# A change to a kernel

A Trainium2 kernel in raw Bass. Each change is traced through the code before it is run; then its result is given, and at the end why.

## The inputs

From the reference program:

~~~python
D_MODEL = 1024
BATCH = 1
SEQ = 512
DEPTH = 1
DEC_BATCH = 8
DEC_SEQ = 1
PAST_LEN = 4096
PAGE_SIZE = 128
HEAD_DIM = 64
W_MIX = D_MODEL
W_ATT = W_MIX // 2
W_MLSTM = W_MIX - W_ATT
H_ATT = W_ATT // HEAD_DIM
H_MLSTM = W_MLSTM // HEAD_DIM
DILATIONS = ((128, 1), (512, 4), (2048, 16))
MAX_WINDOW = 2048
ATT_BLOCK = 128
ROPE_THETA = 10000.0
CONV_W = 4
MLSTM_CHUNK = 64
PEER_HEADS = 8
PEER_NKEYS = 128
PEER_EXPERTS = PEER_NKEYS * PEER_NKEYS
PEER_DKEY = 256
PEER_TOPK = 16
PEER_BLOCK = 256
PROJ_SIZES = (W_ATT, W_ATT, W_ATT, 2 * W_MLSTM, W_MLSTM, 2 * H_MLSTM, W_MLSTM)
PROJ = sum(PROJ_SIZES)
EPS = 1e-6
NEG = -1e30
kernel_name = 'hymba_dilated_mlstm_peer_step'
_drawn_inputs = setup_inputs
def setup_inputs(seed: int = 0) -> dict:
    key = jax.random.key(seed)
    ks = jax.random.split(key, 24)
    f32 = jnp.float32
    def nrm(k, shape, scale):
        return scale * jax.random.normal(k, shape, f32)
    wb = min(MAX_WINDOW, PAST_LEN)
    forget_bias = jnp.linspace(3.0, 6.0, H_MLSTM, dtype=f32)
    b_gates = jnp.concatenate([nrm(ks[8], (DEPTH, H_MLSTM), 0.1),
                               forget_bias[None, :] + nrm(ks[9], (DEPTH, H_MLSTM), 0.1)], axis=-1)
    return {
        'x_prompt': nrm(ks[0], (BATCH, SEQ, D_MODEL), 1.0),
        'x_sample': nrm(ks[1], (DEC_BATCH, DEC_SEQ, D_MODEL), 1.0),
        'cache_attn_k': nrm(ks[2], (DEPTH, DEC_BATCH, wb, H_ATT, HEAD_DIM), 1.0),
        'cache_attn_v': nrm(ks[3], (DEPTH, DEC_BATCH, wb, H_ATT, HEAD_DIM), 1.0),
        'state_mlstm_C': nrm(ks[4], (DEPTH, DEC_BATCH, H_MLSTM, HEAD_DIM, HEAD_DIM), 0.1),
        'state_mlstm_n': nrm(ks[5], (DEPTH, DEC_BATCH, H_MLSTM, HEAD_DIM), 0.1),
        'state_mlstm_m': nrm(ks[6], (DEPTH, DEC_BATCH, H_MLSTM), 0.5),
        'state_mlstm_conv': nrm(ks[7], (DEPTH, DEC_BATCH, CONV_W - 1, 2 * W_MLSTM), 1.0),
        'norm1_g': 1.0 + nrm(ks[10], (DEPTH, D_MODEL), 0.02),
        'w_in': nrm(ks[11], (DEPTH, D_MODEL, PROJ), D_MODEL ** -0.5),
        'att_qnorm_g': 1.0 + nrm(ks[12], (DEPTH, HEAD_DIM), 0.02),
        'att_knorm_g': 1.0 + nrm(ks[13], (DEPTH, HEAD_DIM), 0.02),
        'b_gates': b_gates,
        'mlstm_conv_w': nrm(ks[14], (DEPTH, CONV_W, 2 * W_MLSTM), CONV_W ** -0.5),
        'mlstm_conv_b': nrm(ks[15], (DEPTH, 2 * W_MLSTM), 0.02),
        'mlstm_norm_g': 1.0 + nrm(ks[16], (DEPTH, W_MLSTM), 0.02),
        'w_out': nrm(ks[17], (DEPTH, W_MIX, D_MODEL), W_MIX ** -0.5),
        'norm2_g': 1.0 + nrm(ks[18], (DEPTH, D_MODEL), 0.02),
        'peer_w_query': nrm(ks[19], (DEPTH, D_MODEL, PEER_HEADS * PEER_DKEY), D_MODEL ** -0.5),
        'peer_qnorm_g': 1.0 + nrm(ks[20], (DEPTH, PEER_DKEY), 0.02),
        'peer_subkeys': nrm(ks[21], (DEPTH, PEER_HEADS, 2, PEER_NKEYS, PEER_DKEY // 2), (PEER_DKEY // 2) ** -0.5),
        'peer_u': nrm(ks[22], (DEPTH, PEER_EXPERTS, D_MODEL), D_MODEL ** -0.5),
        'peer_v': nrm(ks[23], (DEPTH, PEER_EXPERTS, D_MODEL), PEER_HEADS ** -0.5),
    }
def setup_inputs(seed=0):
    import zlib
    import numpy as np
    out = dict(_drawn_inputs(seed))
    spreads = {}
    factors = {'att_qnorm_g': 7.507,
     'att_knorm_g': 2.824,
     'mlstm_norm_g': 2.905,
     'norm2_g': 3.147,
     'peer_qnorm_g': 3.573}
    for name, (base, spread) in spreads.items():
        noise = np.random.default_rng([zlib.crc32(name.encode()), seed]).standard_normal(out[name].shape)
        drawn = base * np.exp(spread * noise) if base else spread * noise
        out[name] = jnp.asarray(drawn.astype(out[name].dtype))
    for name, factor in factors.items():
        out[name] = (out[name] * factor).astype(out[name].dtype)
    return out
~~~

## The kernel

This version passes the check below. Parts that the changes do not touch are left out, as marked.

~~~python
import math
import concourse.bass as bass
from concourse import mybir
F32 = mybir.dt.float32
BF16 = mybir.dt.bfloat16
U32 = mybir.dt.uint32
ALU = mybir.AluOpType
ACT = mybir.ActivationFunctionType
AX = mybir.AxisListType
P = 128
D = 1024
KT = D // P
SEQ = 512
DB = 8
NT = SEQ + DB
HALF = NT // 2
NPT = SEQ // P
NTT = NPT + 1
H = 8
DH = 64
WID = H * DH
CW = 4
TOPK = 16
NKEYS = 128
EPS = 1e-6
NEG = -1e30
LOWEST = -3.0e38
NCACHE = 2048
DIL = ((128, 1), (512, 4), (2048, 16))
GC = 4
# ... lines 31 to 39 stand in the diff
PRING = 4
RING = 5
NSC = 16
TROWS = 10
SSLOTS = DB * H * TOPK // P
XSLOTS = SSLOTS + EXTRA * H * TOPK // P
TSLOTS = XSLOTS + H * TOPK
BATCH = 4
# ... lines 48 to 55 stand in the diff
assert TILE_FIRST[NG] == TSLOTS and TSLOTS % BATCH == 0
WRING = 4
SEAM = NG - 2
EARLY_ROWS = 3
LAST_EVEN = (NG - 1) * GC - 1
UP_ROWS = 9
def paced(s):
    return max(0, KT * (NG - 2) * (s - UP_ROWS) // (TSLOTS - UP_ROWS) - 3)
COLT = 32
UPCOLS = (slice(0, DENSE), slice(DENSE, NT))
UPBANK = 512
ODD_ON_ACT = (1, 3, 7)
X_IN = (32, 16, 16, 16)
WARM = 10
AT_EXP = 21
AT_TABLES = 24
AT_GATES = 27
AT_WEIGH = 52
AT_EARLY = 55
# ... lines 75 to 104 left out
def psum_plan():
# ... lines 106 to 114 left out
    for n in range(0, len(att), 2):
        u += [("S", *at) for at in att[n + 2:n + 4]] + [("PT", *at) for at in att[n:n + 2]]
# ... lines 117 to 135 left out
    return {key: n for n, key in enumerate(u)}
def trunk_and_peer(nc, I, O):
# ... lines 138 to 164 left out
    def put(name, shape, dt, off):
        return nc.alloc_sbuf_tensor_at(name, shape, dt, offset=off)
    HT = KT * NT * 4
    a0 = base
    xT = put("xT", [P, KT, NT], F32, a0)
    hs0 = a0 + HT
    h_hi = put("h_hi", [P, KT, NT], BF16, hs0)
    h_lo = put("h_lo", [P, KT, NT], BF16, hs0 + HT // 2)
    ig, lf, fx, ax, lfm, cumB, nrow, mrow = [put(n, [H, NT], F32, hs0 + 2080 * k) for k, n in enumerate(
        ["ig", "lf", "fx", "ax", "lfm", "cumB", "nrow", "mrow"])]
    rates = put("rates", [H, GATED + SEQ], F32, hs0 + 2080 * 2)
    since, until = rates[:, 0:GATED], rates[:, GATED:GATED + SEQ]
    c0 = hs0 + HT
    tables = put("tables", [P, 4, GATED], BF16, c0)
    s_int = put("s_int", [DB * H, 3, TOPK], U32, c0 + 4160)
    s_lists = put("s_lists", [DB * H, 3, TOPK], F32, c0 + 4352)
    s_vrow, s_arow, s_gate = s_lists[:, 0, :].bitcast(U32), s_lists[:, 1, :].bitcast(U32), s_lists[:, 2, :]
    s_tmp = put("s_tmp", [DB * H, 2, TOPK], F32, c0 + 4672)
    s_who = put("s_who", [DB * H, 1], F32, c0 + 4800)
    s_junk = put("s_junk", [DB * H, DB], F32, c0 + 4864)
# ... lines 185 to 192 stand in the diff
    carried = put("carried", [P, H // 2, GATED], F32, c0)
    sSc = put("sSc", [P, 3, DB, H], F32, c0 + 6144)
    PTs = put("PTs", [P, 192], F32, c0 + 6912)
    dP = put("dP", [64, H], F32, c0 + 7680)
    Pd = put("Pd", [DB, H], F32, c0 + 7712)
    k0 = c0 + 4 * NT * 4
    const = put("const", [P, C_END], F32, k0)
    par = put("par", [P, P_END], F32, k0 + C_END * 4)
    s_acc = put("s_acc", [P, D], F32, k0 + 9216)
    ones = put("ones", [P, P], F32, k0 + (C_END + P_END + 1024) * 4)
    st = put("stats", [P, 384], F32, k0 + (C_END + P_END + 1024 + 128) * 4)
    e0 = k0 + (C_END + P_END + 1024 + 128 + 384) * 4
    token_eps, token_rms, token_eps1 = st[:, 328:333], st[:, 333:338], st[:, 338:343]
    final = st[:, 343:375]
    nv, na, ny = st[:, 192:232], st[:, 232:272], st[:, 272:312]
    ident = const[:, C_IDENT:C_IDENT + P]
    iota = const[:, C_IOTA:C_IOTA + P]
    column = const[:, C_COL:C_END].rearrange("p (b c) -> p b c", c=DB)
    maskt = const[:, C_MASK:C_MASK + SEQ]
    causal = const[:, C_CAUSAL:C_CAUSAL + P]
# ... lines 213 to 219 stand in the diff
    kT = put("kT", [P, 4, SEQ], F32, hs0)
    qrow = [put(f"qrow{b}", [P, WID], F32, hs0 + 8192 + 2048 * b) for b in range(3)]
    nM = [put(f"nM{h}", [P, SEQ], F32, B0 + 8320 + 2048 * h if h < 4 else hs0 + 2048 * (h - 4)) for h in range(H)]
    C0 = B0 + HT
    sqT = put("sqT", [P, KT, NT], F32, C0)
    mqkT = put("mqkT", [P, KT, NT], F32, C0)
    hraw = put("hraw", [P, NTT, WID], F32, C0)
    ht = put("ht", [P, WID], F32, C0 + 12288)
    SS = put("SS", [64, 385], F32, C0 + 14336)
    qg = [put(f"qg{b}", [P, 2, NT], F32, C0 + 4160 * b) for b in range(2)]
    qsq = [put(f"qsq{b}", [P, 2, NT], F32, C0 + 8320 + 4160 * b) for b in range(2)]
    kv = [put(f"kv{b}", [P, 3, WID], F32, C0 + 6144 * b) for b in range(2)]
    qks = [put("qks0", [DB, WID], F32, C0 + 12288)]
    D0 = C0 + HT
    qkT = put("qkT", [P, KT, NT], F32, D0)
    mixM = put("mixM", [P, 4, NT], F32, D0 + HT // 2)
    E0 = D0 + HT
    zq = put("zq", [P, NTT, WID], F32, E0)
    zk = put("zk", [P, NTT, WID], F32, E0 + 10240)
    qT = put("qT", [P, NPT, 4, P], F32, E0)
    mixA = put("mixA", [P, 4, NT], F32, B0)
    dtok = put("dtok", [DB, WID], F32, C0 + 14336)
    ktok = put("ktok", [P, NPT, WID], F32, E0 + 10240)
    dm = [put(f"dm{b}", [P, NPT, P], F32, at) for b, at in enumerate((C0 + 10240, E0 + 18432))]
    F0 = E0 + 20480
    zv = put("zv", [P, NTT, WID], F32, F0)
    Cst = put("Cst", [DH + 1, H, DH], F32, F0 + 4096)
    sgo = put("sgo", [P, NTT, WID], F32, F0 + 10240)
    skT = put("skT", [P, 2 * H, P], F32, F0 + 10240)
    mv1 = put("mv1", [P, NTT, H, DH + 1], F32, F0 + 20480)
    G0 = F0 + 20480 + 10400
# ... lines 251 to 257 left out
    msq, mtmp = [put(n, [P, NT], F32, G0 + 8192 + 2080 * k) for k, n in enumerate(["msq", "mtmp"])]
    Dd = [put(f"Dd{h}", [P, NPT, P], F32, (C0 if h < 4 else G0) + 2048 * (h % 4)) for h in range(H)]
    sdm = [put(f"sdm{b}", [P, NPT, P], F32, G0 + 8192 + 2048 * b) for b in range(4)]
    qs = [put(f"qs{b}", [P, GATED], F32, G0 + 16384 + 1536 * b) for b in range(2)]
    Cc = put("Cc", [P, NPT, H // 2, DH + 1], F32, E0)
# ... lines 263 to 270 left out
    kv.append(put("kv4", [P, 3, WID], F32, F0 + 14336))
# ... lines 272 to 276 left out
    assert X0 + 2048 <= nc.sbuf_usable_end, (X0 + 2048 - nc.sbuf_usable_end)
    vals = [put(f"vals{b}", [P, 2, TOPK], F32, E0 + 128 * b) for b in range(2)]
    ixs = [put(f"ixs{b}", [P, 2, TOPK], U32, E0 + 256 + 128 * b) for b in range(4)]
    CI = [put(f"CI{b}", [P, TOPK], U32, E0 + 768 + 64 * b) for b in range(2)]
    abu = put("abu", [P, 2, TOPK], U32, E0 + 896)
    abf = put("abf", [P, 2, TOPK], BF16, E0 + 1024)
    ranks16 = put("ranks16", [P, TOPK, TOPK], BF16, E0 + 1088)
    Ssb = [put(f"Ssb{b}", [P, 2, P], F32, G0 + 4096 + 1024 * b) for b in range(NSC)]
    msq2 = put("msq2", [P, NT], F32, E0 + 1600)
    msq8 = put("msq8", [1, DB, H], F32, E0 + 3712)
    hn = [put(f"hn{b}", [P, NT], F32, D0 + 8192 + 2080 * b) for b in range(4)]
    sq2T = put("sq2T", [P, KT, NT], F32, G0 + 3776)
    sq2sum = put("sq2sum", [P, NT], F32, E0 + 18048)
    qss = put("qss", [P, P], F32, E0 + 3968)
    rest = put("rest", [P, 2, P], F32, E0 + 4672)
    crest = put("crest", [P, TOPK * TOPK], F32, E0 + 5696)
    t_tmp = put("t_tmp", [P, 2, H * TOPK], F32, E0 + 5696)
    t_int = put("t_int", [P, 2, H * TOPK], U32, E0 + 6720)
    cand = put("cand", [P, TOPK, TOPK], F32, E0 + 6720)
    SC = put("SC", [P, NTT, P], F32, E0 + 7744)
    gt = put("gt", [P, NTT, P], F32, E0 + 10304)
    idx = put("idx", [P, NTT, 2, P], F32, E0 + 12864)
    M0 = F0 + 20480
    eq = [put(f"eq{b}", [P, 2, TOPK, TOPK], BF16, M0 + 1024 * b) for b in range(2)]
    ixf = put("ixf", [P, 2, TOPK], F32, M0 + 2048)
    picked = put("picked", [P, 2, TOPK, TOPK], F32, M0 + 2176)
    fold8 = put("fold8", [P, 2, 8, TOPK], F32, M0 + 4224)
    fold4 = put("fold4", [P, 2, 4, TOPK], F32, M0 + 5248)
    fold2 = put("fold2", [P, 2, 2, TOPK], F32, M0 + 5760)
    qz = put("qz", [P, 2, H, 64], F32, D0)
    qzsq = put("qzsq", [P, 2, 64], F32, D0 + 4096)
    u_raw = [put(f"u_raw{b}", [P, KT, GC * P], F32, W0 + 16384 * (1 - b)) for b in range(2)]
    u_hi = [put(f"u_hi{b}", [P, KT, GC * P], BF16, (F0, B0)[b]) for b in range(2)]
# ... lines 310 to 315 stand in the diff
    stage = [put(f"stage{b}", [P, NKEYS, TB], F32, T0 + 16384 * b) for b in range(2)]
    oneR = [put(f"oneR{b}", [P, 4, P, 2], BF16, T0 + 32768 + 2048 * b) for b in range(PRING)]
    assert T0 + 32768 + 2048 * PRING <= W0
# ... lines 319 to 331 stand in the diff
    x_acc = put("x_acc", [P, D], F32, B0)
    x_lists = put("x_lists", [P, 3, P], F32, T0 + 40960)
    x_vrow, x_arow, x_gate = x_lists[:, 0, :].bitcast(U32), x_lists[:, 1, :].bitcast(U32), x_lists[:, 2, :]
    assert T0 + 40960 + 1536 <= W0
    upair = [pa[:, 2 * b:2 * b + 2, :].rearrange("p f t -> p (f t)")[:, UPBANK - UPCOLS[0].stop:UPBANK + NT - UPCOLS[1].start]
             for b in range(2)]
    gbank = [pa[:, 4 + b, :] for b in range(4)]
    ybank = [pa[:, m, :] for m in range(KT)]
    d_qk = nc.dram_tensor("d_qk", (2, DB, WID), F32).ap()
    d_v = nc.dram_tensor("d_v", (DB, WID), F32).ap()
    d_q = nc.dram_tensor("d_q", (DB, WID), F32).ap()
    d_n = nc.dram_tensor("d_n", (H, SEQ), F32).ap()
    d_since = nc.dram_tensor("d_since", (H, GATED), F32).ap()
    d_g = nc.dram_tensor("d_g", (2, DB, H), F32).ap()
# ... lines 346 to 353 stand in the diff
        return [sem(n) for n in names.split()]
    x_in = [sem(f"x_in{k}") for k in range(KT // 2)]
    par_in, const_in, wg_in, cst_in = sems("par_in const_in wg_in cst_in")
    w_in = [sem(f"w_in{b}") for b in range(2)]
    kv_in = [sem(f"kv_in{b}") for b in range(5)]
    dve, act_o, pool_o = sems("dve_order act_order pool_order")
    ones_set, sq_done, h_done, head_squares, ax_done, ln_done, lf_done, m_done, enm_done = sems(
        "ones_set sq_done h_done head_squares ax_done ln_done lf_done m_done enm_done")
    conv_done, silu_done, kscaled, conv_out = sems("conv_done silu_done kscaled conv_out")
    rope_done, new_done, kp_out, vp_out, m_out = sems("rope_done new_done kp_out vp_out m_out")
    att_exp, att_inv, att_pv, att_out = sems(
        "att_exp att_inverse att_pv att_out")
    ml_diag, ml_exp, ml_wk, ml_norm = sems("ml_diag ml_exp ml_wk ml_norm")
    q_in = [sem(f"query_row_in{b}") for b in range(3)]
    n_in = [sem(f"row_maxima_in{half}") for half in range(2)]
    wa_made, wa_added = sems("attention_out_made attention_out_added")
    scr_g, scr_qk, scr_v = sems("scr_g scr_qk scr_v")
    sml_in, ss_in, h4_in, c_in = sems("sml_in ss_in h4_in c_in")
    k_used, s_neg, s_exp, s_prob, v_weighted, v_used = sems(
        "k_used s_neg s_exp s_prob v_weighted v_used")
    ms_ready, ms_exp, ms_made, ms_out, Cp_out = sems("ms_ready ms_exp ms_made ms_out Cp_out")
    sq2_done, h2_done, hn_done, hhi_done, hs_done, ms_rows = sems(
        "sq2_done h2_done hn_done hhi_done hs_done mean_square_rows")
    g_sub, g_exp, tb_done, tb_high = sems("g_sub g_exp tb_done tb_high")
    qz_zero, s_used, rank_steps, one_hot, looked = sems("qz_zero scores_used rank_steps one_hot_ranks looked_up")
    tb_made, tb_read, gl_one, gl_L, gl_mm, gl_ev = sems(
        "tb_made tb_read gl_one gl_L gl_mm gl_ev")
    g_stored, a_stored, as_stored = ([sem(f"{n}{b}") for b in range(2)] for n in ("g_stored", "a_stored", "as_stored"))
    u_in, v_in, early_in = ([sem(f"{n}{b}") for b in range(2)] for n in ("u_in", "v_in", "early_in"))
    early_steps, early_stored = sems("early_weighed_then_low early_stored")
    uhi_done, ulo_done, vhi_done, vlo_done = sems("uhi_done ulo_done vhi_done vlo_done")
    a_made, a_gelu, w_prod, whi_done, wlo_done, w_used, y_made, y_added = sems(
        "a_made a_gelu w_prod whi_done wlo_done w_used y_made y_added")
    s_steps, s_rows_set, s_moved, s_made, s_out = sems(
        "sample_steps sample_rows_set sample_lists_moved sample_made sample_out")
    t_weighed, t_added = sems("tile_weighed tile_added")
    gu_in, w_stored = ([sem(f"{n}{b}") for b in range(2)] for n in ("gates_up_in", "w_stored"))
    ww_in = [sem(f"w_in_again{b}") for b in range(WRING)]
    t_row_in = [sem(f"tile_row_in{b}") for b in range(TROWS)]
    t_dots_in = [sem(f"tile_dots_in{b}") for b in range(DOTS)]
# ... lines 394 to 400 stand in the diff
            self.eng, self.order, self.count = eng, order, {}
        def __call__(self, ins, signal=None):
            s = signal or self.order
            self.count[s.name] = self.count.get(s.name, 0) + 1
            ins.then_inc(s, 1)
            self.eng.wait_ge(s, self.count[s.name])
        def release(self, ins, key):
            release(ins, key)
            emptied(self.eng, key)
    ATT = [(i, h) for i in range(NPT) for h in range(H)]
    UNITS = [(h, i, P) for h in range(H) for i in range(NPT)] + [(H, NPT, DB * H)]
    TILE = [(P, H * TOPK)] * NPT + [(DB * H, TOPK)]
    LASTS = {"mqk0": ("mqk", 3, 1), "mqk1": ("mqk", 7, 1), "wo0": ("wo", 3, 1), "wo1": ("wo", 7, 1)}
    LASTS.update(q=("qk8",), k=("k", NPT - 1), v=("vm8",), mv=("mv", NPT - 1), mo=("mo", NPT - 1))
    LASTS.update({f"wq{g}": ("wq", 4 * g + 3, 1) for g in range(4)})
    def cache_slot(m):
        return (0, 1, 4)[m % 3] if m < DB else m % 4
    def cache_arrived(eng, m):
        loads = sum(cache_slot(n) == cache_slot(m) for n in range(m + 1))
# ... lines 420 to 426 left out
    with nc.allow_non_contiguous_dma(reason="a few hundred small elements of the decode batch"), block as blk:
        @blk.sync
        def _(sp):
# ... lines 430 to 435 left out
            def load_cache(m):
# ... lines 437 to 445 left out
                for g3, (_, dil) in enumerate(DIL):
# ... lines 447 to 472 left out
            sp.wait_ge(ms_made, 2)
            sp.dma_start(O["Cs"], Cs[:, :, :]).then_inc(ms_out, 16)
            sp.dma_start(O["ns"], sml[0:P:2, 256:320]).then_inc(ms_out, 16)
            sp.dma_start(O["ms"], sml[0:P:2, 320:321]).then_inc(ms_out, 16)
            for m in range(DB + 4, 2 * DB):
                load_cache(m)
            sp.wait_ge(v_used, DB)
            sp.wait_ge(n_in[0], 64)
            for n in range(7, len(WGROUPS)):
                load_weights(n)
                if n == 9:
                    sp.dma_start(skT[:, :, :], I["sk"]).then_inc(const_in, 16)
            def load_u(g):
                if g >= 2:
                    sp.wait_ge(ulo_done, 4 * (g - 1))
                sp.dma_start(u_raw[g % 2][:, :, :].rearrange("p k e -> p (k e)"), I["uT"][g]).then_inc(u_in[g % 2], 16)
            def store_activations(g):
                if g < SEAM:
                    sp.wait_ge(a_gelu, GC * (g + 1))
# ... lines 492 to 498 stand in the diff
                if g >= EARLY + 2:
                    sp.wait_ge(w_prod, GC * (g - EARLY - 1))
                sp.dma_start(g_up[g % 2][:, :, :, :], d_gate[:, :, GC * g:GC * (g + 1), :].rearrange(
                    "a p e t -> p a e t")).then_inc(gu_in[g % 2], 16)
            def store_w(g):
                sp.wait_ge(wlo_done, GC * (g - EARLY + 1))
                sp.dma_start(d_w[g], w_up[g % 2][:, :, :, :].rearrange("p x c t -> p (x c t)")
                             ).then_inc(w_stored[g % 2], 16)
            def store_gates(n):
                sp.wait_ge(gl_ev, min((n + 1) * QUADS, NQUADS))
                sp.dma_start(d_gate[n], stage[n % 2][:, :, :]).then_inc(g_stored[n % 2], 16)
            def load_v(j):
                if j >= 2:
                    sp.wait_ge(vlo_done, 4 * (j - 1))
                sp.dma_start(v_raw[j % 2][:, :, :].rearrange("p c d -> p (c d)"), I["v"][j]).then_inc(v_in[j % 2], 16)
            def load_early(e):
                if e >= 2:
                    sp.wait_ge(early_steps, 2 * (e - 1))
                if e >= 3:
                    sp.wait_ge(early_stored, 16 * (e - 2))
                sp.wait_ge(a_stored[e % 2], 16 * (e // 2 + 1))
                sp.dma_start(g_early[e % 3][:, :, :, :], d_gate[:, :, GC * e:GC * (e + 1), :].rearrange(
                    "a p e t -> p a e t")).then_inc(early_in[e % 2], 16)
                sp.dma_start(a_early[e % 2][:, :, :], d_act[e]).then_inc(early_in[e % 2], 16)
            def store_early(e):
                sp.wait_ge(early_steps, 2 * (e + 1))
                sp.dma_start(d_w[e], w_early[e % 3][:, :, :, :].rearrange("p x c t -> p (x c t)")
                             ).then_inc(early_stored, 16)
            def load_w(j):
                if j >= WRING:
                    sp.wait_ge(w_used, KT * (j - WRING + 1))
                if j >= EARLY:
                    sp.wait_ge(w_stored[j % 2], 16 * ((j - EARLY) // 2 + 1))
                sp.dma_start(w_hl[j % WRING][:, :, :, :].rearrange("p x c t -> p (x c t)"), d_w[j]
                             ).then_inc(ww_in[j % WRING], 16)
            arrived(sp, LASTS["wq2"])
            load_u(0)
            arrived(sp, LASTS["wq3"])
            load_u(1)
            for n in range(NKEYS):
                if n % GC == 1 and n // GC + 2 < NG:
                    load_u(n // GC + 2)
                if n % GC == GC - 1 and n // GC < SEAM:
                    store_activations(n // GC)
                if n in (SEAM * GC, SEAM * GC + 1):
                    store_activations(n - SEAM * GC + SEAM)
                for pair in gate_pairs_at(n):
                    if pair % (QUADS // 2) == QUADS // 2 - 1 or pair == NPAIRS - 1:
# ... lines 547 to 553 stand in the diff
                    load_gates_up(EARLY + 1)
                e = early_at(n, 3)
                if e is not None:
                    if e + 2 < EARLY:
                        load_early(e + 2)
                    store_early(e)
                if n == AT_V:
                    sp.wait_ge(early_stored, 16 * EARLY)
                    load_v(0)
                    load_w(0)
                if n % GC == 1 and n // GC + 1 >= EARLY + 2 and n // GC + 1 < NG:
                    load_gates_up(n // GC + 1)
                if n % GC == 2 and EARLY <= n // GC - 1 < SEAM:
                    store_w(n // GC - 1)
                if n == NKEYS - GC - 2:
                    sp.wait_ge(ulo_done, 4 * (NG - 1))
                    load_v(1)
            sp.wait_ge(a_made, made_at(NKEYS - 1))
            load_w(1)
            for j in range(2, NG):
# ... lines 574 to 582 left out
        def _(pool):
# ... lines 584 to 621 left out
            for half in range(2):
                for t in range(2):
                    pool.dma_start(sml[half:P:2, t * DH:(t + 1) * DH],
                                   d_qk[t].rearrange("b (h d) -> (b h) d", h=H)).then_inc(sml_in, 16)
                for t in range(2):
                    pool.dma_start(sml[half:P:2, 160 + t:161 + t],
# ... lines 628 to 691 left out
            pool.memset(qss[:, :], 0.0)
            pool.memset(qz[:, :, :, :], 0.0).then_inc(qz_zero, 1)
            for s, v in ((m_out, 16), (vp_out, VP_OUT), (kp_out, KP_OUT), (Cp_out, CP_OUT), (ms_out, MS_OUT)):
                pool.wait_ge(s, v)
            for u, (h, i, r) in enumerate(UNITS):
                P4 = lambda x: x.then_inc(pool_o, 1)
                pool.wait_ge(one_hot, u + 1)
                P4(pool.tensor_copy(ixf[0:r, :, :], ixs[u % 4][0:r, :, :]))
                pool.wait_ge(pool_o, SQUARES + 5 * u + 1)
                P4(pool.tensor_tensor(picked[0:r], eq[u % 2][0:r], ixf[0:r, :, :].unsqueeze(3).to_broadcast(
                    [r, 2, TOPK, TOPK]), ALU.mult))
                for n, (src, dst) in enumerate(((picked, fold8), (fold8, fold4), (fold4, fold2))):
                    w = 8 >> n
                    pool.wait_ge(pool_o, SQUARES + 5 * u + 2 + n)
                    P4(pool.tensor_tensor(dst[0:r], src[0:r, :, 0:w, :], src[0:r, :, w:2 * w, :], ALU.add))
                pool.wait_ge(pool_o, SQUARES + 5 * u + 5)
                pool.tensor_tensor(idx[0:r, i, :, (h % H) * TOPK:(h % H + 1) * TOPK], fold2[0:r, :, 0, :],
                                   fold2[0:r, :, 1, :], ALU.add).then_inc(looked, 1)
                pool.wait_ge(looked, u + 1)
# ... lines 711 to 722 stand in the diff
                    pool.wait_ge(t_weighed, b - DOTS + 1)
                pool.indirect_dma_start(t_dots[:, s:s + 1], None, d_acts, bass.IndirectOffsetOnAxis(
                    ap=t_arow[:, s:s + 1], axis=0)).then_inc(t_dots_in[b % DOTS], 16)
            def slot_row(s):
                if s >= TROWS:
                    pool.wait_ge(t_added, s - TROWS + 1)
                pool.indirect_dma_start(trow[s % TROWS][:, :], None, v_rows, bass.IndirectOffsetOnAxis(
                    ap=t_vrow[:, s:s + 1], axis=0)).then_inc(t_row_in[s % TROWS], 16)
            pool.wait_ge(s_moved, MOVED)
            pool.wait_ge(a_gelu, kept_at(SEAM, 0))
            for s in range(EARLY_ROWS):
                slot_row(s)
            for b in range(2):
                pool.wait_ge(as_stored[b], 16 * (NG // 2))
                pool.wait_ge(a_stored[b], 16 * (EARLY // 2))
            for s in range(LEAD + EARLY_ROWS):
                slot_dot(s)
            pool.wait_ge(a_gelu, made_at(LAST_EVEN))
            slot_row(EARLY_ROWS)
# ... lines 742 to 748 left out
            for s in range(UP_ROWS, TSLOTS):
# ... lines 750 to 752 left out
                if s + LEAD < TSLOTS:
                    slot_dot(s + LEAD)
        @blk.scalar
        def _(act):
# ... lines 757 to 805 left out
            for n, key in enumerate((("sq",), ("sk",))):
# ... lines 807 to 841 left out
            for n, (i, h) in enumerate(ATT):
# ... lines 843 to 906 left out
            def gelu(n):
                g, c = n // GC, n % GC
                act.wait_ge(a_made, made_at(n))
                if c == 0 and g >= 2:
                    if g - 2 < EARLY:
                        act.wait_ge(a_stored[g % 2], 16 * (g // 2))
# ... lines 913 to 915 left out
                cols = slice(0, NT if g < SEAM else DENSE)
                A(act_f[g % 2][:, c, cols], upair[n % 2][:, cols], ACT.Gelu).then_inc(a_gelu, 1)
            def gelu_kept(g):
                act.wait_ge(w_prod, GC * (g - 1 - EARLY))
                act.wait_ge(as_stored[g % 2], 16 * (g // 2))
                for c in range(GC):
                    act.wait_ge(a_made, kept_at(g, c))
                    A(act_f[g % 2][:, c, DENSE:NT], gbank[c][:, 0:KEPT], ACT.Gelu).then_inc(a_gelu, 1)
            def evacuate(q):
                n = q // QUADS
                if q % QUADS == 0 and n >= 2:
                    act.wait_ge(g_stored[n % 2], 16 * (n // 2))
                act.wait_ge(gl_mm, q + 1)
                at = 4 * (q % QUADS)
                A(stage[n % 2][:, :, at:at + 4], gbank[q % 4].rearrange("p (t e) -> p e t", t=4), ACT.Copy
# ... lines 931 to 937 left out
            def w_high_up(i):
# ... lines 939 to 942 left out
                A(w_up[g % 2][:, 0, c, :], w_f[i % 2][:, :], ACT.Copy).then_inc(whi_done, 1)
            def weighed_high(e):
                act.wait_ge(early_steps, 2 * e + 1)
                A(w_early[e % 3][:, 0, :, :], a_early[e % 2][:, :, :], ACT.Copy).then_inc(act_o, 1)
# ... lines 947 to 966 left out
            for n in range(NKEYS):
# ... lines 968 to 970 left out
                if n % GC == GC - 1 and n // GC + 2 < NG:
# ... lines 972 to 988 left out
            act.wait_ge(ulo_done, 4 * NG)
            for j in range(1, NG):
                v_high(j)
        @blk.vector
        def _(v):
# ... lines 994 to 1030 left out
            for n, dst in enumerate((ig, fx)):
                for f in range(2):
                    at = COLT * (2 * n + f)
                    t = slice(f * HALF, (f + 1) * HALF)
                    ins = tt(dst[:, t], bk[at:at + H, 0:HALF], rstd[at:at + H, t], ALU.mult)
# ... lines 1036 to 1193 left out
            for n, (i, h) in enumerate(ATT):
# ... lines 1195 to 1234 left out
            def heads_out(pair):
# ... lines 1236 to 1243 left out
                for x, h in enumerate(hs):
# ... lines 1245 to 1323 left out
            at = {}
            def step(name, ins):
                at[name] = len(at) + 1
                ins.then_inc(rank_steps, 1)
            def after(name):
                v.wait_ge(rank_steps, at[name])
# ... lines 1330 to 1471 left out
            for i in range(NTT):
                r, n = TILE[i]
                after(("total", i))
                step(("share", i), v.reciprocal(nv[0:r, i * H:i * H + n // TOPK], nv[0:r, i * H:i * H + n // TOPK]))
            for i in range(NTT):
                after(("share", i))
# ... lines 1478 to 1489 left out
            sdo(v.tensor_copy(t_gate[:, XSLOTS:TSLOTS], gt[:, NPT - 1, :]))
            sdo(v.tensor_tensor_reduce(t_tmp[:, 1, :], ident, iota, 1.0, float(EXTRA), ALU.mult, ALU.add, t_who[:, :]))
            sdo(ts(t_tmp[:, 0, :], second, float(KEPT), t_who[:, :], ALU.mult, ALU.add))
            sdo(stt(t_arow[:, XSLOTS:TSLOTS], first, float(KEPT * P), t_tmp[:, 0, :], ALU.mult, ALU.add))
# ... lines 1494 to 1499 left out
            sdo(stt(t_vrow[:, XSLOTS:TSLOTS], second, float(GC), t_tmp[:, 0, :], ALU.mult, ALU.add))
# ... lines 1501 to 1503 left out
            sdo(ts(t_who[tail, :], t_who[tail, :], -float(P), None, ALU.add))
            sdo(ts(t_tmp[tail, 0, :], second, float(KEPT), t_who[tail, :], ALU.mult, ALU.add))
# ... lines 1506 to 1513 left out
            sdo(v.tensor_reduce(xsel[:, :], ident.rearrange("p (h t) -> p t h", t=EXTRA), AX.X, ALU.add))
# ... lines 1515 to 1517 left out
            sdo(ts(s_who[:, :], s_who[:, :], float(EXTRA + P), None, ALU.add))
# ... lines 1519 to 1527 left out
            sdo(v.tensor_copy(seld2[0:n64, :], seld))
            sdo(v.tensor_copy(t_gate[0:n64, 0:SSLOTS], s_gate[:, 0:SSLOTS]))
            sdo(v.tensor_copy(t_arow[0:n64, 0:SSLOTS], s_arow[:, 0:SSLOTS]))
            sdo(v.tensor_copy(t_vrow[0:n64, 0:SSLOTS], s_vrow[:, 0:SSLOTS]), s_rows_set)
# ... lines 1532 to 1546 left out
                    "p (q t) -> p q t", q=4).unsqueeze(2).to_broadcast([P, 4, P, 2])
                tt(oneL[u % 2][:, :, :, :], keys, each(0), ALU.is_equal).then_inc(gl_one, 1)
                if u >= PRING:
                    v.wait_ge(gl_mm, 2 * (u - PRING + 1))
                tt(oneR[u % PRING][:, :, :, :], keys, each(1), ALU.is_equal)
                v.wait_ge(gl_one, u + 1)
                for part in range(2):
                    tt(gateL[u % PRING][:, part, :, :, :], oneL[u % 2][:, :, :, :], each(2 + part), ALU.mult
                       ).then_inc(gl_L, 1)
            def v_low(g, s):
                v.wait_ge(vhi_done, g * GC + s + 1)
                if g >= 2 and s == 0:
                    v.wait_ge(w_used, KT * (g - 1))
                tt(v_lo[g % 2][:, s, :], v_raw[g % 2][:, s, :], v_hi[g % 2][:, s, :], ALU.subtract).then_inc(vlo_done, 1)
            def weigh_up(i):
                g, c = EARLY + i // GC, i % GC
                v.wait_ge(a_gelu, made_at(EARLY * GC + i))
                if c == 0:
                    v.wait_ge(gu_in[g % 2], 16 * ((g - EARLY) // 2 + 1))
# ... lines 1566 to 1572 stand in the diff
                v.wait_ge(whi_done, i + 1)
                tt(w_up[g % 2][:, 1, c, :], w_f[i % 2][:, :], w_up[g % 2][:, 0, c, :], ALU.subtract).then_inc(wlo_done, 1)
            def weigh_early(e):
                v.wait_ge(early_in[e % 2], 32 * (e // 2 + 1))
                split = lambda x: x.rearrange("p c (a t) -> p c a t", a=NBLK)
                tt(split(a_early[e % 2][:, :, :]), split(a_early[e % 2][:, :, :]),
                   g_early[e % 3][:, :, :, :].rearrange("p a c t -> p c a t"), ALU.mult).then_inc(early_steps, 1)
            def early_rest(e):
                v.wait_ge(act_o, len(ODD_ON_ACT) + 2 + e + 1)
                tt(w_early[e % 3][:, 1, :, :], a_early[e % 2][:, :, :], w_early[e % 3][:, 0, :, :], ALU.subtract
                   ).then_inc(early_steps, 1)
            def slot_row(s):
                if s % BATCH == 0:
                    b = s // BATCH
                    v.wait_ge(t_dots_in[b % DOTS], 16 * BATCH * (b // DOTS + 1))
                    if s == 0:
                        v.wait_ge(s_moved, MOVED)
                    sdo(tt(t_wts[:, s:s + BATCH], t_dots[:, s:s + BATCH], t_gate[:, s:s + BATCH], ALU.mult), t_weighed)
                v.wait_ge(t_row_in[s % TROWS], 16 * (s // TROWS + 1))
                acc = s_acc if s < SSLOTS else x_acc if s < XSLOTS else t_acc
                if s in (0, SSLOTS, XSLOTS):
# ... lines 1594 to 1601 left out
            for n in range(6 * GC, NKEYS):
                if n // GC + 1 < NG - 1:
                    u_low(n // GC + 1, n % GC)
                if n == SEAM * GC:
                    for s in range(4):
                        u_low(NG - 1, s)
# ... lines 1608 to 1610 left out
                if i == 1:
                    v.wait_ge(s_moved, MOVED)
# ... lines 1613 to 1630 left out
            for j in range(2, NG):
# ... lines 1632 to 1642 left out
        def _(pe):
            def product(dst, pairs, key=None, each=None):
                for n, (l, r) in enumerate(pairs):
# ... lines 1646 to 1657 left out
            def gates(k):
                pe.wait_ge(h_done, k + 1)
                for n in range(2):
                    for f in range(2):
                        at = COLT * (2 * n + f)
                        mm = pe.matmul(bk[at:at + H, 0:HALF], wg[:, k, n * H:(n + 1) * H], hT[:, k, halves[f]],
# ... lines 1664 to 1686 left out
            for n, src in enumerate((msq, rstd)):
# ... lines 1688 to 1694 left out
            def sample_pair(key, first, second):
                wa, wb = weights_arrived(pe, first), weights_arrived(pe, second)
                bk = claim(pe, key)
                for k in range(KT):
                    for at, w in ((0, wa), (COLT, wb)):
                        mm = pe.matmul(bk[at:at + DB, :], hT[:, k, SEQ:NT], w[:, k, :],
# ... lines 1701 to 1711 left out
            for n, key in enumerate((("sq",), ("sk",))):
# ... lines 1713 to 1718 left out
            for x, src in enumerate((arow, enm, until)):
# ... lines 1720 to 1763 left out
            def values(n):
                (i, h), at = ATT[n], slice(ATT[n][1] // 2 * P, (ATT[n][1] // 2 + 1) * P)
# ... lines 1766 to 1769 left out
                for j in range(i + 1):
                    for x in range(2):
                        mm = pe.matmul(acc[i % 2][DH * x:DH * (x + 1), at], zv[:, j, (h + x) * DH:(h + x + 1) * DH],
# ... lines 1773 to 1793 left out
            for n, (i, h) in enumerate(ATT):
# ... lines 1795 to 1833 left out
            def numerators(pair):
# ... lines 1835 to 1841 left out
                for i in range(NPT):
                    out = slice(i * (DH + 1), (i + 1) * (DH + 1))
                    for x, h in enumerate(hs):
                        mm = pe.matmul(bks[x][:, out], sdm[h % 4][:, i, :], mv1[:, i, h, :], start=True, stop=(i == 0))
                    for x, h in enumerate(hs):
# ... lines 1847 to 1945 left out
            def up(n):
# ... lines 1947 to 1951 left out
                for k in range(KT):
                    for x, (w, hs) in enumerate(((u_hi, h_hi), (u_hi, h_lo), (u_lo, h_hi))):
# ... lines 1954 to 1959 left out
            def up_kept(g):
                pe.wait_ge(ulo_done, g * 4 + 4)
                pe.wait_ge(gl_ev, NQUADS)
                for c in range(GC):
                    if g > SEAM:
                        pe.wait_ge(a_gelu, kept_at(SEAM, c))
                    for k in range(KT):
                        for x, (w, hs) in enumerate(((u_hi, h_hi), (u_hi, h_lo), (u_lo, h_hi))):
# ... lines 1968 to 1970 left out
            def transposed_tables():
                pe.wait_ge(looked, len(UNITS))
                for i in range(NPT - 1):
                    pe.wait_ge(tb_done, i + 1)
                    for x, src in enumerate((idx[:, i, 0, :], idx[:, i, 1, :], gt[:, i, :])):
# ... lines 1976 to 2008 left out
            for g in range(NG):
                pe.wait_ge(vlo_done, g * GC + GC)
                if g < SEAM:
                    pe.wait_ge(ww_in[g % WRING], 16 * (g // WRING + 1))
                    wt = w_hl[g % WRING]
                else:
                    pe.wait_ge(wlo_done, LATE_KEYS)
                    wt = w_up[g % 2]
                for m in ((4, 5, 6, 7, 0, 1, 2, 3) if g == 0 else range(KT)):
                    if g == 0 and m in (0, 2):
                        pe.wait_ge(a_gelu, made_at(NKEYS - 2 + m // 2))
                    for c in range(GC):
                        for x, (w, z) in enumerate(((v_hi, 0), (v_hi, 1), (v_lo, 0))):
                            mm = pe.matmul(ybank[m][:, 0:DENSE], w[g % 2][:, c, m * P:(m + 1) * P], wt[:, z, c, 0:DENSE],
                                           start=(g == 0 and c == 0 and x == 0),
                                           stop=(g == NG - 1 and c == GC - 1 and x == 2))
                    if g == NG - 1:
                        pe.wait_ge(t_added, TSLOTS)
                        product(ybank[m][:, DENSE:GATED], [(x_acc[:, m * P:(m + 1) * P], xsel[:, :])])
                        turn(ybank[m][:, GATED:SEQ], t_acc[:, m * P:(m + 1) * P], P).then_inc(y_made, 1)
                    else:
                        mm.then_inc(w_used, 1)
                    if g == NG - 1 and m == 3:
                        pe.wait_ge(y_added, 1)
                        for k in range(KT):
                            mm = product(ybank[0][:, k * DB:(k + 1) * DB], [(s_acc[:, k * P:(k + 1) * P], seld2[:, :])])
                        mm.then_inc(s_made, 1)
def constants():
# ... lines 2037 to 2049 left out
    for at, fn in ((C_COS, np.cos), (C_SIN, np.sin)):
        t = fn(ang.astype(np.float64)).astype(np.float32).reshape(NTT, P, 32)
        c[:, at:at + 160] = t.transpose(1, 0, 2).reshape(P, 160)
# ... lines 2053 to 2059 left out
def kernel(x_prompt, x_sample, cache_attn_k, cache_attn_v, state_mlstm_C, state_mlstm_n, state_mlstm_m,
# ... lines 2061 to 2072 left out
    at = dict(q=0, k=WID, v=2 * WID, mqk0=3 * WID, mqk1=4 * WID, mv=5 * WID, mo=6 * WID + 16)
    wo, wq = np.asarray(w_out)[0], np.asarray(peer_w_query)[0]
    groups = []
    for g in WGROUPS:
        if g in at:
            groups.append(w[:, at[g]:at[g] + 512])
# ... lines 2079 to 2095 left out
    ins = dict(
# ... lines 2097 to 2105 left out
        uT=A(np.asarray(peer_u)[0].reshape(NG, GC * P, KT, P).transpose(0, 3, 2, 1).reshape(NG, P, KT * GC * P)),
        v=A(np.asarray(peer_v)[0].reshape(NG, GC, P, D).transpose(0, 2, 1, 3).reshape(NG, P, GC * D)),
# ... lines 2108 to 2115 left out
    I = {n: nc.dram_tensor(f"in_{n}", a.shape, mb.dt.from_np(a.dtype), kind="ExternalInput").ap() for n, a in ins.items()}
    O = {n: nc.dram_tensor(f"out_{n}", s, F32, kind="ExternalOutput").ap() for n, s in outs.items()}
# ... lines 2118 to 2130 left out
~~~

## The check

Each version is built for the chip and then run in the instruction-level simulator with its race detector on. The run must end, and the outputs must be finite and agree with the reference within bounds. A version can fail by a data race, a semaphore race, a deadlock, NaN or inf, wrong values, a read of memory that it has not written, or a refusal by the build. The simulator fills memory that was never written with NaN and refuses most reads of bytes that still belong to an earlier tile. The race detector takes semaphore waits and drains, with what follows from them, as order. Queue order serves between TensorE's matmuls and transposes, except in the row-tile case below; on another engine it does not order a compute instruction's write after an earlier compute instruction's read, whatever the distance. It also counts as data races, when nothing orders them, two engines on one PSUM bank and 32-partition quadrant, reads included; two matmuls from different row tiles of one tiling mode into one bank and quadrant; and two Pool instructions in which different Q7 cores both read or both write the same 16 partitions, the cores being counted from each operand's start partition. A wait on an engine's compute instruction covers its earlier compute instructions. Most reads of SBUF or PSUM bytes last written under another tensor's name are refused, padding included.

## Change 1, to the kernel above

~~~diff
--- before.py
+++ after.py
@@ -31,9 +31,10 @@
 NG = NKEYS // GC
 TB = 32
 GATED = SEQ - P
-EXTRA = 16
+EXTRA = 32
 DENSE = GATED - EXTRA
-NBLK = GATED // TB
+NBLK = -(-DENSE // TB)
+WEIGHED = NBLK * TB
 QUADS = TB // 4
 NQUADS = DENSE // 4
 NPAIRS = NQUADS // 2
@@ -48,8 +49,8 @@
 LEAD = 6
 DOTS = 4
 KEPT = EXTRA + P + DB
-HALVES = P // (EXTRA * H)
-assert HALVES * EXTRA * H == P
+SHARES = P // EXTRA
+assert SHARES * EXTRA == P
 EARLY = 14
 LATE_KEYS = (NG - EARLY) * GC
 TILE_FIRST = [max(0, j - 1) * TSLOTS // (NG - 1) for j in range(NG + 1)]
@@ -185,8 +186,6 @@
     t_lists = put("t_lists", [P, 3, TSLOTS], F32, c0 + 4928)
     t_vrow, t_arow, t_gate = t_lists[:, 0, :].bitcast(U32), t_lists[:, 1, :].bitcast(U32), t_lists[:, 2, :]
     t_dots, t_wts = [put(n, [P, TSLOTS], F32, c0 + 4928 + 4 * TSLOTS * (3 + k)) for k, n in enumerate(["t_dots", "t_wts"])]
-    t_who = put("t_who", [P, 1], F32, c0 + 4928 + 20 * TSLOTS)
-    xsel = put("xsel", [P, EXTRA], F32, c0 + 8064)
     ones_row = put("ones_row", [H, SEQ], F32, c0)
     arow = put("arow", [H, SEQ], F32, c0 + 2048)
     enm = put("enm", [H, SEQ], F32, c0 + 4096)
@@ -213,7 +212,6 @@
     cosT = const[:, C_COS:C_SIN].rearrange("p (i r) -> p i r", r=32)
     sinT = const[:, C_SIN:C_SEL].rearrange("p (i r) -> p i r", r=32)
     seld = const[0:64, C_SEL:C_SELH]
-    seld2 = put("seld2", [P, DB], F32, c0 + 8000)
     selh = const[0:64, C_SELH:C_COL]
     B0 = e0
     hT = put("hT", [P, KT, NT], F32, B0)
@@ -310,6 +308,9 @@
     u_lo = [put(f"u_lo{b}", [P, KT, GC * P], BF16, (D0 + 8192, B0 + 8192)[b]) for b in range(2)]
     act_f = [put(f"act_f{b}", [P, GC, NT], F32, C0 + 8320 * b) for b in range(2)]
     keys2 = put("keys2", [P, P, 2], BF16, D0)
+    xsel = put("xsel", [P, EXTRA], F32, D0 + 512)
+    seld2 = put("seld2", [P, DB], F32, D0 + 640)
+    t_who = put("t_who", [P, 1], F32, D0 + 672)
     gateL = [put(f"gateL{b}", [P, 2, 4, P, 2], BF16, E0 + 4096 * b) for b in range(PRING)]
     oneL = [put(f"oneL{b}", [P, 4, P, 2], BF16, E0 + 16384 + 2048 * b) for b in range(2)]
     T0 = F0 + 8192
@@ -319,13 +320,13 @@
     v_raw = [put(f"v_raw{b}", [P, GC, D], F32, (T0, W0 + 16384)[b]) for b in range(2)]
     v_hi = [put(f"v_hi{b}", [P, GC, D], BF16, (T0 + 16384, W0)[b]) for b in range(2)]
     v_lo = [put(f"v_lo{b}", [P, GC, D], BF16, (T0 + 24576, W0 + 8192)[b]) for b in range(2)]
-    a_early = [put(f"a_early{b}", [P, GC, GATED], F32, T0 + 6144 * b) for b in range(2)]
+    a_early = [put(f"a_early{b}", [P, GC, WEIGHED], F32, T0 + 6144 * b) for b in range(2)]
     g_early = [put(f"g_early{b}", [P, NBLK, GC, TB], F32, T0 + 12288 + 6144 * b) for b in range(3)]
-    w_early = [put(f"w_early{b}", [P, 2, GC, GATED], BF16, T0 + 12288 + 6144 * b) for b in range(3)]
-    w_hl = [put(f"w_hl{b}", [P, 2, GC, GATED], BF16, at) for b, at in enumerate((E0 + 12288, F0, E0, E0 + 6144))]
-    w_f = [put(f"w_f{b}", [P, GATED], F32, T0 + 38912 + 1536 * b) for b in range(2)]
+    w_early = [put(f"w_early{b}", [P, 2, GC, WEIGHED], BF16, T0 + 12288 + 6144 * b) for b in range(3)]
+    w_hl = [put(f"w_hl{b}", [P, 2, GC, WEIGHED], BF16, at) for b, at in enumerate((E0 + 12288, F0, E0, E0 + 6144))]
+    w_f = [put(f"w_f{b}", [P, WEIGHED], F32, T0 + 38912 + 1536 * b) for b in range(2)]
     g_up = [put(f"g_up{b}", [P, NBLK, GC, TB], F32, E0 + 6144 * b) for b in range(2)]
-    w_up = [put(f"w_up{b}", [P, 2, GC, GATED], BF16, (D0 + 1024, T0 + 32768)[b]) for b in range(2)]
+    w_up = [put(f"w_up{b}", [P, 2, GC, WEIGHED], BF16, (D0 + 1024, T0 + 32768)[b]) for b in range(2)]
     trow = [put(f"trow{b}", [P, D], F32, at) for b, at in enumerate(
         [c0, k0 + 1024, k0 + 5120, D0 + 8192, D0 + 12288] + [hs0 + 4096 * k for k in range(4)] + [C0])]
     t_acc = put("t_acc", [P, D], F32, B0 + 12288)
@@ -346,8 +347,8 @@
     d_new = nc.dram_tensor("d_new", (DB, H), F32).ap()
     d_h = nc.dram_tensor("d_h", (P, 32), F32).ap()
     d_gate = nc.dram_tensor("d_gate", (NBLK, P, NKEYS, TB), F32).ap()
-    d_act = nc.dram_tensor("d_act", (NG, P, GC, GATED), F32).ap()
-    d_w = nc.dram_tensor("d_w", (NG, P, 2 * GC * GATED), BF16).ap()
+    d_act = nc.dram_tensor("d_act", (NG, P, GC, WEIGHED), F32).ap()
+    d_w = nc.dram_tensor("d_w", (NG, P, 2 * GC * WEIGHED), BF16).ap()
     d_acts = nc.dram_tensor("d_acts", (NKEYS * P * KEPT, 1), F32).ap()
     v_rows = I["v"].rearrange("g p (c d) -> (g p c) d", d=D)
     def sems(names):
@@ -394,7 +395,7 @@
     y_out = sem("y_out")
     GAINS = NPT
     SQUARES = GAINS + KT - 1
-    MOVED = (2 + HALVES * H) * 16
+    MOVED = (2 + SHARES) * 16
     CONV_OUT, KP_OUT, VP_OUT, MS_OUT, CP_OUT, SML_IN = 3 * 16, (NPT + 1) * 16, (NPT + 1) * 16, 3 * 16, 2 * 16, 9 * 16
     class Ordered:
         def __init__(self, eng, order):
@@ -492,7 +493,7 @@
                 else:
                     sp.wait_ge(a_gelu, kept_at(g, GC - 1))
                 if g < EARLY:
-                    sp.dma_start(d_act[g], act_f[g % 2][:, :, 0:GATED]).then_inc(a_stored[g % 2], 16)
+                    sp.dma_start(d_act[g], act_f[g % 2][:, :, 0:WEIGHED]).then_inc(a_stored[g % 2], 16)
                 kept = d_acts[GC * P * KEPT * g:GC * P * KEPT * (g + 1), :].rearrange("(c p b) o -> p c (b o)", p=P, b=KEPT)
                 sp.dma_start(kept, act_f[g % 2][:, :, DENSE:NT]).then_inc(as_stored[g % 2], 16)
             def load_gates_up(g):
@@ -547,7 +548,7 @@
                         store_gates(pair // (QUADS // 2))
                 if n == AT_WEIGH:
                     for b in range(2):
-                        sp.wait_ge(g_stored[b], 16 * (NBLK // 2))
+                        sp.wait_ge(g_stored[b], 16 * ((NBLK + 1 - b) // 2))
                     load_early(0)
                     load_gates_up(EARLY)
                     load_early(1)
@@ -711,12 +712,10 @@
             pool.wait_ge(s_rows_set, 1)
             pool.dma_start(t_lists[DB * H:P, :, 0:SSLOTS], s_lists[:, :, SSLOTS:TOPK]).then_inc(s_moved, 16)
             pool.dma_start(seld2[DB * H:P, :], seld).then_inc(s_moved, 16)
-            for half in range(HALVES):
-                for h in range(H):
-                    at = EXTRA * (H * half + h)
-                    pool.dma_start(t_lists[at:at + EXTRA, :, SSLOTS:XSLOTS],
-                                   x_lists[P - EXTRA:P, :, h * TOPK + half * (XSLOTS - SSLOTS):][:, :, 0:XSLOTS - SSLOTS]
-                                   ).then_inc(s_moved, 16)
+            for share in range(SHARES):
+                at, n = EXTRA * share, XSLOTS - SSLOTS
+                pool.dma_start(t_lists[at:at + EXTRA, :, SSLOTS:XSLOTS], x_lists[P - EXTRA:P, :, n * share:n * share + n]
+                               ).then_inc(s_moved, 16)
             def slot_dot(s):
                 b = s // BATCH
                 if s % BATCH == 0 and b >= DOTS:
@@ -1566,7 +1565,7 @@
                 if i >= 2:
                     v.wait_ge(wlo_done, i - 1)
                 tt(w_f[i % 2][:, :].rearrange("p (a t) -> p a t", a=NBLK),
-                   act_f[g % 2][:, c, 0:GATED].rearrange("p (a t) -> p a t", a=NBLK), g_up[g % 2][:, :, c, :],
+                   act_f[g % 2][:, c, 0:WEIGHED].rearrange("p (a t) -> p a t", a=NBLK), g_up[g % 2][:, :, c, :],
                    ALU.mult).then_inc(w_prod, 1)
             def w_low_up(i):
                 g, c = EARLY + i // GC, i % GC
~~~

### Trace

1. The hunks in order.
- Constants: `EXTRA` 16 to 32, `NBLK` now from `DENSE`, new `WEIGHED`.
- `SHARES` replaces `HALVES`.
- `t_who`, `xsel` and `seld2` leave the `c0` block and go to `D0 + 512`, `+640` and `+672`.
- `a_early`, `w_early`, `w_hl`, `w_f`, `w_up`, `d_act`, `d_w`: last dimension becomes `WEIGHED`.
- `MOVED`: new count.
- `store_activations`: narrower store to `d_act`.
- The `AT_WEIGH` wait on `g_stored`: a count per buffer.
- The Pool list moves: four DMAs instead of eight.
- `weigh_up`: narrower read of `act_f`.

2. Derived numbers. `GATED` = 384, `DENSE` = 352, `NBLK` = 11, `WEIGHED` = 352. `NQUADS` = 88, `QUADS` = 8, `NPAIRS` = 44. `SSLOTS` = 8, `XSLOTS` = 8 + 32·8·16/128 = 40, `TSLOTS` = 168. `KEPT` = 168, `SHARES` = 4. `TILE_FIRST[32]` = 31·168//31 = 168 and 168 % 4 = 0, so both asserts hold. `DENSE` is an exact multiple of `TB`, so no weighed column lies past the dense ones.

3. Does the longer `t_lists` fit at `c0`? It takes 3·168·4 = 2016 bytes, c0+4928 to 6944. `t_dots` follows to 7616 and `t_wts` to 8288. `k0` is c0 + 4·520·4 = c0+8320. It fits with 32 bytes left. The old homes of `t_who` (8288 by the old formula), `seld2` (8000) and `xsel` (8064) would have collided, hence the move. `dP` and `Pd` at 7680 and 7712 were already under the old lists' end of 7968 and serve the earlier decode attention.

4. Who else owns D0+512 to D0+676? `keys2` is 128·2·2 = 512 bytes and ends exactly at D0+512. `xsel` is 32·4 = 128 bytes, to 640; `seld2` 32 bytes, to 672; `t_who` 4 bytes, to 676. `w_up[0]` starts at D0+1024, `u_lo[0]` and `trow[3]` at D0+8192. Nothing printed that is live late touches these bytes.
The earlier owner is `qz`, D0 to D0+4096. Could a DVE write to `t_who` or `xsel` precede a PE read of `qz`? The sample unit is the last of `UNITS`, and its scores come from `qz`. The first `t_who` write stands after the `("share", i)` loop for all five tiles, which waits `after(("total", i))` including the sample. The softmax totals need those scores, so the PE reads are finished by data flow. The lines that form the scores are left out, but the totals cannot exist without them.

5. First writers under the new names. `t_who`: written by the `tensor_tensor_reduce` accumulator before `t_who[:, :]` is read. `xsel`: the whole [128, 32] is written by `tensor_reduce`. `seld2`: rows 0 to 63 by `tensor_copy`, rows 64 to 127 by the Pool DMA counted in `s_moved`. The PE reads both after `t_added` reaches 168, and DVE has waited `MOVED` at `s == 0` before adding, so this order is transitive.

6. Is `xsel` right with 32 columns? `"p (h t) -> p t h"` with t = 32 gives h = 4, so `xsel[p, t]` = 1 when p % 32 = t. The move for share 0 copies `x_lists[96:128, :, 0:32]` to partitions 0 to 31, share 1 columns 32:64 to 32 to 63, share 3 columns 96:128 to 96 to 127. Partition 32·share + t holds token t, matching `xsel`. The shares cover all 128 of `H * TOPK`. Destination columns are 8 to 39, 32 wide.

7. `MOVED` = (2 + 4)·16 = 96. The increments are the sample list, the `seld2` half and four shares: six DMAs of 16. The waiters at `s == 0`, `i == 1` and on Pool need the whole total, so no partial count is read. `w_f[1]` spans T0+40448 to 41856 and overlaps `x_lists` at T0+40960; the `i == 1` wait on `MOVED` guards that.

8. Kept indices. `act_f[..., 352:520]` is 168 columns = `KEPT`. For tile 3, `t_who` = p + 32, and token 384 + p sits at 32 + p. For the tail, p + 32 − 128 = p − 96 for partitions 96 to 127, so 0 to 31. The sample adds 32 + 128 = 160. The slice `tail` itself is left out; start 96 is what a tail of 32 rows needs. Every index is below 128·128·168 = 2752512, which is below 2^24, so fp32 is exact, as the Trainium skill's page on VectorE requires.

9. PSUM. `upair` is [160:680]: columns 0 to 351 end at bank column 511 and 352 onward start the next bank, so no matmul output crosses a bank. `gbank[c][:, 0:168]` fits. At the end `ybank` holds 0:352, 352:384 and 384:512, contiguous. The Trainium skill's PSUM page says a first matmul clears flags and not data, and the dense group is finished for that m before `product` runs.

10. Gate blocks. `store_gates` fires at pair % 4 = 3, or at pair 43. As 43 % 4 = 3, this gives 11 stores and no duplicate. Buffer 0 has n = 0, 2, ..., 10, six stores; buffer 1 has five. The waits are (12 − 0)//2 = 6 and (12 − 1)//2 = 5: 96 and 80. They match exactly; the old formula would have left block 10 unwaited. `evacuate` at n = 10 waits for `g_stored[0]` ≥ 80, blocks 0 to 8. `gate_pairs_at` is left out; it has two pairs fewer to place before `AT_WEIGH`.

11. Weighed shapes. `g_early` is 11·4·32·4 = 5632 bytes and `w_early` 2·4·352·2 = 5632 over it, both inside the 6144 stride. `weigh_early` splits 352 into 11 × 32. `weigh_up` reads `act_f` 0:352, which `gelu` writes even for g ≥ `SEAM` through `DENSE`. `w_hl` is read 0:352, its full width, all loaded from `d_w`.

12. Can the longer slot list deadlock? `paced(167)` = 240·158//159 − 3 = 235, group 29 partly used. Slot 167 falls in [`TILE_FIRST[31]` = 162, 168). If DVE takes it in iteration 31, it has already made the low parts for group 29. In the middle, slot 86 asks 240·77//159 − 3 = 113, group 14, while `TILE_FIRST[16]` = 81 places it at iteration 16. At the start, `TILE_FIRST[2]` is 5 instead of 4, so slot 4 may be consumed earlier; its row and dots come from Pool's pre-pace section, and dots 4 to 7 are among the nine issued first. The DVE placement lines are left out.

13. Region reuse by the accumulators: `x_acc` still starts at slot 8, and `t_acc` starts at slot 40 instead of 24, which is later and thus safer against `u_lo[1]`.

14. Weighing. Counts, shapes, index arithmetic and byte ranges agree throughout. The riskiest new access is the DVE write of `t_who` and `xsel` over `qz`, closed by `after(("total", i))`. What remains is the unseen placement of pairs and rows. The forecast is a pass.

Verdict before the run: it passes the check (chance of passing: 86 in 100).

### Result

The version passed the check.

## Why change 1 passed

A near version deadlocked:

~~~text
DeadlockException: Deadlock detected!
simulate(): machine quiescent with 43 timeline(s) still parked — deadlock:
  core 0 I-1489: parked on SemWait { wait: SyncWait { sync_type: semaphore, id: 219, ant_name: Some("a_gelu"), wait_mode: sem_ge_imm, wait_value: Some(121), wait_reg: None }, receive_overhead_ns: 8 }
  core 0 I-15081: parked on SemWait { wait: SyncWait { sync_type: semaphore, id: 219, ant_name: Some("a_gelu"), wait_mode: sem_ge_imm, wait_value: Some(57), wait_reg: None }, receive_overhead_ns: 29 }
~~~

From that version to this one (the hunks that bear on the fault; 4 others are left out):

~~~diff
--- before.py
+++ after.py
@@ -34,5 +34,6 @@
 EXTRA = 32
 DENSE = GATED - EXTRA
-NBLK = GATED // TB
+NBLK = -(-DENSE // TB)
+WEIGHED = NBLK * TB
 QUADS = TB // 4
 NQUADS = DENSE // 4
@@ -548,5 +549,5 @@
                 if n == AT_WEIGH:
                     for b in range(2):
-                        sp.wait_ge(g_stored[b], 16 * (NBLK // 2))
+                        sp.wait_ge(g_stored[b], 16 * ((NBLK + 1 - b) // 2))
                     load_early(0)
                     load_gates_up(EARLY)
~~~

The easiest place to break was the `AT_WEIGH` wait for gate blocks. With `EXTRA` = 32, `DENSE` is 352 and `NQUADS` 88, so `store_gates` runs for blocks 0 to 10: six on `g_stored[0]` (96) and five on `g_stored[1]` (80). Now `NBLK = -(-DENSE // TB)` is 11 and `16 * ((NBLK + 1 - b) // 2)` asks for exactly 96 and 80.

The near version kept `GATED // TB` = 12 and `16 * (NBLK // 2)` = 96 for both buffers. `g_stored[1]` stops at 80, so SP stays at that wait and issues no `load_early`, no `load_gates_up` and no later `load_u`. This follows from the code.

The message prints two of 43 parked timelines and does not name `g_stored`. Its `a_gelu` waits for 121 and 57 are likely downstream: the first fits Pool's `kept_at(SEAM, 0)`, and the engine of the second cannot be told from the printed lines; `kept_at` and `made_at` are left out.

Before the change, 12 blocks and 92 quads gave six stores per buffer, so `NBLK // 2` was right. In the near version a twelfth block would also have been loaded from `d_gate` without ever being stored; the new `NBLK` and `WEIGHED` remove it.

On a chip. No chip run of this version is shown, and a pass in the simulator leaves that open.

The trace in hindsight. Step 10 decided it: eleven stores, waits of 96 and 80.

Step 3 is false in "The old homes of `t_who` (8288 by the old formula), `seld2` (8000) and `xsel` (8064) would have collided": `t_wts` ends at 8288, where the 4 bytes of `t_who` would begin, below `k0` at 8320. Only `seld2` and `xsel` collide. Step 1 names the three moved tensors in another order than their new addresses; step 4 pairs them rightly.

Step 12 is false in "`TILE_FIRST[16]` = 81 places it at iteration 16": `TILE_FIRST[17]` = 16·168//31 = 86, so slot 86 has index 17.

Steps 4, 8, 10 and 12 leaned on left-out lines: score formation, `tail`, `gate_pairs_at` and slot placement. The pass settles these doubts for the simulator only.

To carry over. When a change shrinks how many blocks are produced, derive the block count from the produced range, and recount each alternating buffer's stores against its wait, since an odd count splits unevenly.
